# A change to a kernel

A Trainium2 kernel in Tile. Each change is traced through the code before it is run; then its result is given, and at the end why.

## The inputs

From the reference program:

~~~python
D_MODEL = 1024
BATCH = 1
SEQ = 512
DEPTH = 2
DEC_BATCH = 8
DEC_SEQ = 4
PAST_LEN = 2048
PAGE_SIZE = 128
MIX_WIDTH = D_MODEL
GDN_HEADS = 4
GDN_HEAD_DIM = (MIX_WIDTH // 2) // GDN_HEADS
GDN_KEY = GDN_HEADS * GDN_HEAD_DIM
GDN_VAL = GDN_HEADS * GDN_HEAD_DIM
CONV_WIDTH = 4
CONV_CH = 2 * GDN_KEY + GDN_VAL
GDN_CHUNK = 64
SWA_HEADS = 8
SWA_KV_HEADS = 2
SWA_WIDTH = MIX_WIDTH - GDN_VAL
SWA_HEAD_DIM = SWA_WIDTH // SWA_HEADS
SWA_GROUP = SWA_HEADS // SWA_KV_HEADS
SWA_KV_WIDTH = SWA_KV_HEADS * SWA_HEAD_DIM
WINDOW = 128
D_FF = 2816
EPS = 1e-6
L2_EPS = 1e-6
OFF_Z = CONV_CH
OFF_B = OFF_Z + GDN_VAL
OFF_A = OFF_B + GDN_HEADS
OFF_SQ = OFF_A + GDN_HEADS
OFF_SK = OFF_SQ + SWA_WIDTH
OFF_SV = OFF_SK + SWA_KV_WIDTH
IN_COLS = OFF_SV + SWA_KV_WIDTH
kernel_name = "hymba_gdn_swa_sink_macaron_step"
~~~

The reference program's inputs, by name, type and shape:

~~~text
x_prompt: float32 [1, 512, 1024]
x_sample: float32 [8, 4, 1024]
state_gdn_conv: float32 [2, 8, 3, 1536]
state_gdn: float32 [2, 8, 4, 128, 128]
cache_swa_k: float32 [2, 8, 128, 2, 64]
cache_swa_v: float32 [2, 8, 128, 2, 64]
ffn1_norm: float32 [2, 1024]
ffn1_w_gate: float32 [2, 1024, 2816]
ffn1_w_up: float32 [2, 1024, 2816]
ffn1_w_down: float32 [2, 2816, 1024]
mix_norm: float32 [2, 1024]
w_in: float32 [2, 1024, 2824]
gdn_conv_w: float32 [2, 4, 1536]
gdn_a_log: float32 [2, 4]
gdn_dt_bias: float32 [2, 4]
gdn_out_norm: float32 [2, 128]
swa_sinks: float32 [2, 8]
swa_out_norm: float32 [2, 512]
w_out: float32 [2, 1024, 1024]
ffn2_norm: float32 [2, 1024]
ffn2_w_gate: float32 [2, 1024, 2816]
ffn2_w_up: float32 [2, 1024, 2816]
ffn2_w_down: float32 [2, 2816, 1024]
final_norm: float32 [1024]
~~~

## The kernel

This version passes the check below. Parts that the changes do not touch are left out, as marked.

~~~python
from contextlib import ExitStack
import concourse.bass as bass
import concourse.tile as tile
from concourse import mybir
from concourse._compat import with_exitstack
F32 = mybir.dt.float32
F32R = mybir.dt.float32r
U32 = mybir.dt.uint32
ACTF = mybir.ActivationFunctionType
ALU = mybir.AluOpType
AX = mybir.AxisListType
PSUM = bass.MemoryType.PSUM
DRAM = bass.MemoryType.DRAM
P = 128
NP = 512
NS = 32
NTOK = NP + NS
D = 1024
KD = D // P
DFF = 2816
NHID = DFF // P
HALVES = ((0, 256), (256, 288))
HT = NTOK // 2
T0, T1 = slice(0, HT), slice(HT, NTOK)
EPS = 1e-6
# ... lines 26 to 33 stand in the diff
NFIRST = 2
STEPS = 1
PRIO = dict(conv_states=3, gates=3, k_stream=2, inverse=0, chain=1, gate=3, q_stream=1, v_stream=1, gate_silu=1, kv_stream=0, swa_out=3, attention=2, samples=2, sample_attention=3, sample_states=3)
@with_exitstack
def kernel_body(
    ctx: ExitStack,
# ... lines 40 to 42 left out
    gdn_a_log, gdn_dt_bias, gdn_out_norm, swa_sinks, swa_out_norm, w_out,
    ffn2_norm, ffn2_w_gate, ffn2_w_up, ffn2_w_down, final_norm,
    y_prompt, y_sample, new_conv_p, new_gdn_p, new_k_p, new_v_p,
    new_conv_s, new_gdn_s, new_k_s, new_v_s,
):
    nc = tc.nc
# ... lines 49 to 55 stand in the diff
    small = ctx.enter_context(tc.tile_pool(name="small", bufs=2))
    acc_p = ctx.enter_context(tc.tile_pool(name="acc", bufs=4, space=PSUM))
    mx_p = ctx.enter_context(tc.tile_pool(name="mx", bufs=4, space=PSUM))
    dram_p = ctx.enter_context(tc.tile_pool(name="dram", bufs=1, space=DRAM))
    def slot(shape, name, dt=F32):
        return slot_p.tile(shape, dt, tag="s", name=name)
# ... lines 62 to 67 left out
    def sm(name, shape, bufs=1):
        return small.tile(list(shape), F32, tag=name, name=name, bufs=bufs)
# ... lines 70 to 77 left out
    def spawn(gen, lag=1):
        streams.append([gen, lag, PRIO[gen.__name__]])
    def pump(steps=1):
# ... lines 81 to 84 left out
        while steps > 0:
# ... lines 86 to 107 left out
    def cmask(name, shape=(P, P)):
        return const.tile(list(shape), F32, name=name)
    def sel(t, pattern, base, chan, fill, op=ALU.is_ge):
        pool.affine_select(out=t, in_=t, pattern=pattern, compare_op=op, fill=fill, base=base, channel_multiplier=chan)
# ... lines 112 to 114 left out
    ones = cmask("ones")
    pool.memset(ones, 1.0)
    mhalf = cmask("mhalf", (P, 8))
    pool.memset(mhalf, -0.5)
    def load_par_rows(l, eng):
        rows = slot([77, P], "prow")
        eng.dma_start(out=rows[0:8], in_=ffn1_norm[l].rearrange("(k p) -> k p", p=P))
        eng.dma_start(out=rows[8:16], in_=mix_norm[l].rearrange("(k p) -> k p", p=P))
        eng.dma_start(out=rows[16:24], in_=ffn2_norm[l].rearrange("(k p) -> k p", p=P))
        eng.dma_start(out=rows[24:72], in_=gdn_conv_w[l].rearrange("w (t p) -> (w t) p", p=P))
        eng.dma_start(out=rows[72:73], in_=gdn_out_norm[l:l + 1, :])
        eng.dma_start(
            out=rows[73:77].rearrange("t (g d) -> t g d", g=2),
            in_=swa_out_norm[l].rearrange("(g t d) -> t g d", g=2, t=4),
        )
        return rows
    def load_par(l, rows):
        ps = mx([P, 77], "ps_par")
        transpose(ps, rows)
        pt = const.tile([P, 77], F32, name=f"par{l}")
        act.copy(out=pt, in_=ps)
        gnw = const.tile([P, 1], F32, name=f"gnw{l}")
        dve.tensor_scalar(out=gnw, in0=pt[:, 72:73], scalar1=0.5 * P ** 0.5, scalar2=None, op0=ALU.mult)
        return dict(
            n1=pt[:, 0:8], nm=pt[:, 8:16], n2=pt[:, 16:24],
            conv=pt[:, 24:72].rearrange("p (w t) -> p t w", t=12),
            gnw=gnw, swn=pt[:, 73:77],
        )
    M = {}
    def mixer_constants():
        upper = cmask("upper")
        pool.memset(upper, 1.0)
        sel(upper, [[1, P]], 0, -1, 0.0)
# ... lines 148 to 153 stand in the diff
        def pair_mask(name, b, transposed=False, new=cmask):
            m = new(name)
            n = P // (2 * b)
            v = m.rearrange("p (n e c) -> p n e c", e=2, c=b)
            pool.memset(m, 0.0)
            w = v[:, :, 1 if transposed else 0, :]
            pool.memset(w, 1.0)
# ... lines 161 to 168 stand in the diff
            pool.memset(m, 1.0)
# ... lines 170 to 180 stand in the diff
        pool.tensor_tensor(out=upper4, in0=blk4, in1=upper, op=ALU.mult)
        negu4 = cmask("negu4")
        pool.tensor_scalar(out=negu4, in0=upper4, scalar1=-1.0, scalar2=-NEG, op0=ALU.add, op1=ALU.mult)
        seg32 = cmask("seg32", (P, 32))
# ... lines 185 to 208 stand in the diff
        gt = const.tile([P, 2, 17], F32, name=f"gate{l}")
# ... lines 210 to 224 stand in the diff
            dve.tensor_reduce(out=sks[:, gg:gg + 1], in_=pick, axis=AX.X, op=ALU.add)
        nea = const.tile([P, 17], F32, name=f"nea{l}")
        act.activation(out=nea, in_=gt[:, 0], func=ACTF.Exp)
        dve.tensor_scalar(out=nea, in0=nea, scalar1=-1.0, scalar2=None, op0=ALU.mult)
        p.update(nea=nea, dtb=gt[:, 1], sink=sk, sinks=sks)
# ... lines 230 to 232 left out
    td = [dram_p.tile([P, 256], F32, name=f"td{w}") for w in range(2)]
    def head_rows(t, h):
        return t.rearrange("(h c r) -> h c r", h=4, c=4)[h][:, 0:P * P].rearrange("c (j i) -> j c i", i=P)
    def diag(t):
# ... lines 237 to 243 stand in the diff
            self.blk = {b: [] for b in BLOCKS}
            self.xh, self.xl, self.stage, self.sq = [], [], 0, None
            self.seen = 0
        def split(self, k, half):
            if half == 0:
                self.xh.append(slot([P, NTOK], "xh", F32R))
                self.xl.append(slot([P, NTOK], "xl", F32R))
            o, n = HALVES[half]
            self.split_half(k, half, x[k][:, o:o + n])
        def split_half(self, k, half, v):
            h, lo, w = self.xh[k], self.xl[k], self.nw[:, k:k + 1]
            o, n = HALVES[half]
            s = slice(o, o + n)
            act.activation(out=h[:, s], in_=v, func=ACTF.Copy, scale=w)
            dve.scalar_tensor_tensor(
                out=lo[:, s], in0=v, scalar=w, in1=h.bitcast(F32)[:, s], op0=ALU.mult, op1=ALU.subtract)
        def blocks(self, i):
            (a, v), (b, w) = ((x[k], self.nw[:, k:k + 1]) for k in (2 * i, 2 * i + 1))
            def part(name, t, sc):
                hl = slot([P, 2, HT], "xhl", F32R)
                h, lo = hl[:, 0], hl[:, 1]
                if sc is None:
                    act.copy(out=h, in_=t)
                    dve.tensor_tensor(out=lo, in0=t, in1=h.bitcast(F32), op=ALU.subtract)
                else:
                    act.activation(out=h, in_=t, func=ACTF.Copy, scale=sc)
# ... lines 270 to 288 stand in the diff
            per = 2 if half == 0 else 1
            for k0 in range(0, KD, 8 if half == 0 else 1):
                ps = [mx([P, per, n], "ps_x") for _ in range(4 if half == 0 else 1)]
                ks = range(k0, k0 + per * len(ps))
                at = [ps[(k - k0) // per][:, (k - k0) % per] for k in ks]
                for c in cs:
                    for k in ks:
                        t = rows[c][k // 4]
                        m = t.shape[0]
                        transpose(at[k - k0][:, c * P - o:c * P - o + m], t[:, (k % 4) * P:(k % 4 + 1) * P])
                if self.nw is None:
                    self.first_gain()
                for k in ks:
                    (act.copy if k % 2 else dve.tensor_copy)(out=x[k][:, o:o + n], in_=at[k - k0])
                    if half and k % 2:
                        self.blocks(k // 2)
        def first_gain(self):
            ps = acc([P, KD], "ps_n1")
            transpose(ps, n1)
            self.nw = const.tile([P, KD], F32, name="n1t")
            act.copy(out=self.nw, in_=ps)
        def first_sums(self, rows):
            st = self.st = sm("st", (P, 5), 2)
            sq = sm("ss0", (P, 5, 2))
            pool.memset(sq, 0.0)
            for c, (t, u) in enumerate(rows):
                for i, v in enumerate((t, u)):
# ... lines 316 to 331 left out
        def tile(self, k):
            xk = x[k] if self.src is None else self.src[k]
            if self.seven:
                if k % 2:
                    self.blocks(k // 2)
            elif self.nw is not None:
                self.split(k, 0)
                self.split(k, 1)
            s2 = slot([P, NTOK], "sq")
            act.activation(out=s2, in_=xk, func=ACTF.Square)
            if self.sq is None:
                self.sq = s2
            else:
                self.seen += 1
                eng = dve if self.seen == self.n - 1 else pool
                eng.tensor_tensor(out=self.sq, in0=self.sq, in1=s2, op=ALU.add)
# ... lines 348 to 371 left out
        def advance(self):
            if self.stage == 0:
                self.sums()
            elif self.stage == 1:
                self.spread()
                for f in waiting:
                    f()
                waiting.clear()
    class Final:
# ... lines 381 to 387 left out
        def tile(self, k):
            self.norm.tile(k)
            if k:
                self.turn(k - 1)
        def turn(self, k):
# ... lines 393 to 401 left out
            self.y.append(y)
        def finish(self):
            self.norm.sums()
            self.turn(KD - 1)
            st = self.norm.st
            yp = y_prompt[0].rearrange("(c p) (k f) -> k p c f", p=P, f=P)
            for k in range(KD):
# ... lines 409 to 411 left out
                elif k % 4 == 1:
                    for c in range(4):
                        act.activation(out=y[:, c], in_=y[:, c], func=ACTF.Copy, scale=st[:, c:c + 1])
# ... lines 415 to 423 left out
    def when(norm, f):
        if norm.stage == 2:
            f()
# ... lines 427 to 516 stand in the diff
            hi, lo = w[k // 4]
            for a, b in ((hi, rh), (hi, rl), (lo, rh)):
                pe.matmul(ps, a[:, k % 4], b, start=(k == 0 and a is hi and b is rh), stop=(k == kn - 1 and a is lo))
                pump(STEPS)
    def project(w, rhs, kn, evac, late=0):
        if not late:
            for i, (o, n) in enumerate(HALVES):
                ps = acc([P, n], "ps_d")
                mm3(ps, w, rhs, o, n, range(kn), kn)
                evac(i, o, n, ps)
            return
        pss = [acc([P, n], "ps_d") for o, n in HALVES]
        for ks in (range(kn - late), range(kn - late, kn)):
            for i, (o, n) in enumerate(HALVES):
                mm3(pss[i], w, rhs, o, n, ks, kn)
        for i, (o, n) in enumerate(HALVES):
            evac(i, o, n, pss[i])
    def scaled_evac(norm, dst, rb=None):
        def evac(i, o, n, ps):
            when(norm, lambda: dve.tensor_tensor(
                out=dst[:, o:o + n], in0=ps, in1=norm.rb[:, o:o + n], op=ALU.mult))
        return evac
    def mm7(ps, w, blk, ks=range(4), start=False):
        hi, lo = w
        for k in ks:
            rh, rl = blk[k]
            for i, (a, b) in enumerate(((hi, rh), (hi, rl), (lo, rh))):
                pe.matmul(ps, a[:, k], b, start=start and k == 0 and i == 0, stop=k == 3 and i == 2,
                          skip_group_check=not start)
                pump(STEPS)
    def gate_up(norm, first):
# ... lines 548 to 594 stand in the diff
        return g, u
    tail = []
    def ffn(norm, nxt, after=None, before_last=None):
        for h0, kn in HID:
            hh, hlo = [], []
            for j in range(h0, h0 + kn):
                g, u = gate_up(norm, j == 0)
                th = slot([P, NTOK], "th")
                act.activation(out=th, in_=g, func=ACTF.Tanh, scale=0.5)
                dve.scalar_tensor_tensor(out=th, in0=th, scalar=1.0, in1=g, op0=ALU.add, op1=ALU.mult)
                dve.tensor_tensor(out=th, in0=th, in1=u, op=ALU.mult)
                def parts(th=th):
                    a = slot([P, NTOK], "hh", F32R)
                    b = slot([P, NTOK], "hl", F32R)
                    act.copy(out=a, in_=th)
                    dve.tensor_tensor(out=b, in0=th, in1=a.bitcast(F32), op=ALU.subtract)
                    hh.append(a)
                    hlo.append(b)
                tail.append(parts)
            for f in tail:
                f()
# ... lines 616 to 627 stand in the diff
                after()
                after = None
    def mixer_loads(l, p, pre):
        cst = []
        for c0 in range(0, 12, 4):
            cst.append(slot([24, 4 * P], "cst"))
            nc.sync.dma_start(out=cst[-1], in_=state_gdn_conv[l].rearrange("s w c -> (s w) c")[:, c0 * P:(c0 + 4) * P])
        wba = sm("wba", (P, KD, NS))
        pool.memset(wba, 0.0)
        nc.sync.dma_start(out=wba[:, :, 0:8], in_=w_in[l][:, 2048:2056].rearrange("(k p) c -> p k c", p=P))
        dve.tensor_tensor(out=wba[:, :, 0:8], in0=wba[:, :, 0:8], in1=bc(p["nm"], 2, 8), op=ALU.mult)
        pre.update(cst=cst, wba=wba)
    def mixer(l, p, norm, nxt, pre):
        xt = (norm.xh, norm.xl)
        upper, upper4, pm = M["upper"], M["upper4"], M["pm"]
        F = {}
        heads = [{} for _ in range(4)]
        kqs = sm("kqs", (P, 2, P))
        vs = mat("vs")
        cstt = sm("cstt", (P, 12, 24))
        qe = sm("qe", (P, 17))
        O = [None] * KD
        def ready(*names):
            while not all(n in F for n in names):
                yield 1
        def conv_states():
            for i in range(3):
                ps = mx([P, 4, 24], "ps_cst")
                for c in range(4):
                    transpose(ps[:, c], pre["cst"][i][:, c * P:(c + 1) * P])
                    yield 0
                act.copy(out=cstt[:, 4 * i:4 * i + 4], in_=ps)
# ... lines 660 to 750 left out
        def conv_dense(w, ct):
            cin = slot([P, SLOT], "cin")
            samp = cin[:, 515:571].rearrange("p (s r) -> p s r", r=7)
            pool.memset(cin[:, 0:3], 0.0)
            def evac(i, o, n, ps):
                def f():
                    rb = norm.rb
                    dve.tensor_tensor(out=cin[:, 3 + o:3 + o + 256], in0=ps[:, 0:256], in1=rb[:, o:o + 256], op=ALU.mult)
                    if i:
                        dve.tensor_tensor(
                            out=samp[:, :, 3:7], in0=ps[:, 256:288].rearrange("p (s t) -> p s t", t=4),
                            in1=rb[:, NP:NTOK].rearrange("p (s t) -> p s t", t=4), op=ALU.mult)
                when(norm, f)
            project(w, xt, KD, evac)
            return cin
# ... lines 766 to 788 left out
        def conv_rows(cni, ct):
# ... lines 790 to 798 left out
            if F["cn", kind][1] == 4:
                cs = slice(kind * 4 * P, (kind + 1) * 4 * P)
# ... lines 801 to 803 left out
        def kfactors(d, ss, cols, n):
            a, kn = sm("rs_a", (P, n), 4), sm("kn", (P, n), 6)
# ... lines 806 to 855 left out
        def q_stream(h, cin):
# ... lines 857 to 864 left out
            qeps(qe[:, 0:16].rearrange("p (c h) -> p h c", h=4)[:, h], (yield from tsq(ch, 4))[1])
            yield from ready(("NT", h))
# ... lines 867 to 870 left out
            for c in range(4):
                dve.scalar_tensor_tensor(
                    out=d["E"][:, c], in0=ps[:, c], scalar=d["kn"][:, c:c + 1], in1=d["E"][:, c], op0=ALU.mult, op1=ALU.mult)
            F["QK", h] = 1
        def v_stream(h, cin):
            d = heads[h]
            vf = slot([P, NP], "vf")
            cni = conv(cin, 8 + h, vf, vs[:, 32 * h:32 * h + 32])
            F["v", h] = 1
            yield LAG["vconv"]
            yield from conv_rows(cni, 8 + h)
            yield from ready(("NT", h))
            ps = mx([P, 4, P], "ps_v")
            for c, s in enumerate(chunks(vf)):
# ... lines 885 to 889 left out
        def spread(out, t, b):
            n = P // b
            dve.tensor_tensor(
                out=out.rearrange("p c (n i) -> p c n i", i=b), in0=bc(t, 2, n),
                in1=bc(M["bd"][b].rearrange("p (n i) -> p n i", i=b), 1, 4), op=ALU.mult)
        def inverse():
            yield from ready(*(("NT", h) for h in range(4)))
            NT = [heads[h]["NT"] for h in range(4)]
            nb, tb, tt = (slot([P, 16, 16], n) for n in ("nb", "tb", "tt"))
            nc.sync.dma_start(out=nb, in_=diag(nd))
            pool.tensor_copy(out=tb, in_=M["eye16"])
            NM = []
            for h in range(4):
                NM.append(slot([P, 4, P], "NM"))
                pool.tensor_tensor(out=NM[h], in0=NT[h], in1=bc(M["pmt"][16], 1, 4), op=ALU.mult)
            yield LAG["nb"]
            for i in range(1, 16):
                pr = mat("pr", (P, i, i)) if i * i <= P else slot([P, i, i], "pr")
                dve.tensor_tensor(
                    out=pr, in0=bc(nb[:, 0:i, i], 1, i), in1=tb[:, 0:i, 0:i].rearrange("p j c -> p c j"), op=ALU.mult)
                dve.tensor_reduce(out=tb[:, i, 0:i], in_=pr, axis=AX.X, op=ALU.add)
                if i in (6, 10, 13):
                    yield LAG["t"]
            pool.tensor_copy(out=tt, in_=tb.rearrange("p i c -> p c i"))
            T = []
            for w, t in enumerate((tb, tt)):
                nc.sync.dma_start(out=td[w], in_=t.rearrange("p i c -> p (i c)"))
                T.append(slot([P, 16, 16], "T16"))
                nc.sync.dma_start(
                    out=T[w], in_=td[w].rearrange("(q n) (i c) -> n i q c", n=8, i=16))
            yield LAG["T0"]
            T, tt = T
            Tt = [slot([P, 4, P], "Tt") for _ in range(4)]
            for h in range(4):
                spread(Tt[h], tt[:, 4 * h:4 * h + 4], 16)
            for w, b in enumerate((16, 32)):
                ps = mx([P, 16, b], "ps_Y")
                for q in range(16):
                    pe.matmul(ps[:, q], NM[q // 4][:, q % 4], T[:, q], start=True, stop=True)
                    yield -LAG["load"]
                Y = slot([P, 16, b], "Y")
                act.copy(out=Y, in_=ps)
                if w == 0:
                    for h in range(4):
                        pool.tensor_tensor(out=NM[h], in0=NT[h], in1=bc(M["pmt"][32], 1, 4), op=ALU.mult)
# ... lines 935 to 959 left out
                T = T2[0]
# ... lines 961 to 1014 left out
        def chain():
# ... lines 1016 to 1019 left out
            for c in range(4):
                col = [slice(4 * c + h, 4 * c + h + 1) for h in range(4)]
                cs = slice(c * P, (c + 1) * P)
# ... lines 1023 to 1130 left out
            dve.scalar_tensor_tensor(out=QK, in0=ps[:, 1], scalar=d["kn"], in1=E, op0=ALU.mult, op1=ALU.mult)
# ... lines 1132 to 1138 left out
            dve.tensor_tensor(out=T2t, in0=NT, in1=M["pmt"][1], op=ALU.mult)
# ... lines 1140 to 1170 left out
                pool.tensor_tensor(out=um[i], in0=bc(u, 1, 4), in1=bc(M["smask"][:, 4 * i:4 * i + 4], 2, P), op=ALU.mult)
# ... lines 1172 to 1197 left out
        W = {}
# ... lines 1199 to 1226 left out
        def softmax(A, sinkcols):
            n = A.shape[1]
            mxv, nm, ls, es = (sm(q, (P, n), 3) for q in ("smx", "snm", "sls", "ses"))
# ... lines 1230 to 1239 left out
        def attention():
# ... lines 1241 to 1244 left out
            def scores(i):
                n, gg = divmod(i, 2)
# ... lines 1247 to 1299 left out
        def sample_attention():
# ... lines 1301 to 1319 left out
            for gg in range(2):
# ... lines 1321 to 1330 left out
                nw = sm("nw", (P, 4, 8), 2)
                dve.tensor_tensor(out=nw, in0=ps.rearrange("p (s t) -> p t s", t=4), in1=bc(M["own_s"], 1, 4), op=ALU.mult)
# ... lines 1333 to 1345 left out
                dve.tensor_tensor(out=pn, in0=a[:, 0, 0:4], in1=M["tmod"], op=ALU.mult)
                dve.tensor_tensor(out=a[:, 0, 0:4], in0=a[:, 0, 0:4], in1=pn, op=ALU.subtract)
                pw[gg] = sm("pw", (P, 8, 4), 2)
                dve.tensor_tensor(out=pw[gg], in0=bc(pn, 1, 8), in1=bc(M["own_s"], 2, 4), op=ALU.mult)
# ... lines 1350 to 1377 left out
        def emit_o(k, o, half):
# ... lines 1379 to 1381 left out
            cs = slice(HALVES[half][0], sum(HALVES[half]))
# ... lines 1383 to 1385 left out
        def swa_out():
            yield from ready("attn", "sattn")
            on = Norm(None, oswa, 1.0 / 512, 4)
            for hh in range(4):
                on.tile(hh)
# ... lines 1391 to 1394 left out
            for hh in range(4):
                dve.scalar_tensor_tensor(
                    out=oswa[hh], in0=oswa[hh], scalar=p["swn"][:, hh:hh + 1], in1=on.rb, op0=ALU.mult, op1=ALU.mult)
            for half in range(2):
                yield from ready(("gate", 2 * half))
                for hh in range(4):
                    emit_o(hh, oswa[hh], half)
        def gate_silu(h, z):
            th = slot([P, NTOK], "zth")
            act.activation(out=th, in_=z, func=ACTF.Tanh, scale=0.5)
# ... lines 1405 to 1418 left out
        for name in ORDER.split():
            if name == "|":
                drain(lambda: all((n, h) in F for n in ("T", "QK", "VI") for h in range(4)))
                continue
# ... lines 1423 to 1436 stand in the diff
                    spawn(gates(), LAG["t"])
            elif kind == "sq":
                if r8 is None:
                    r8 = slot([P, NTOK], "r8")
                    act.activation(out=r8, in_=norm.rb, func=ACTF.Copy, scale=0.125)
# ... lines 1442 to 1454 stand in the diff
            x[k] = slot([P, NTOK], "x")
            nc.sync.dma_start(out=x[k], in_=xd[k])
        def out_half(w, q, half):
            o, n = HALVES[half]
            ps = acc([P, n], "ps_d")
            mm3(ps, w, ([a[0] for a in O], [a[1] for a in O]), o, n, range(KD), KD)
            xv = x[q][:, o:o + n]
            dve.tensor_tensor(out=xv, in0=ps, in1=xv, op=ALU.add)
        for q0, q1 in ((0, NFIRST), (NFIRST, KD)):
# ... lines 1464 to 1475 stand in the diff
    for l in range(depth):
# ... lines 1477 to 1482 stand in the diff
        n = P if c < 4 else NS
        rows.append([slot([n, 512], "xtok") for _ in range(2)])
        for i in range(2):
            fs = slice(512 * i, 512 * i + 512)
            nc.sync.dma_start(
                out=rows[c][i],
                in_=x_prompt[0, c * P:(c + 1) * P, fs] if c < 4 else x_sample.rearrange("s t d -> (s t) d")[:, fs])
# ... lines 1490 to 1518 stand in the diff
        ffn(n2, norm)
    norm.finish()
_INS = ['x_prompt', 'x_sample', 'state_gdn_conv', 'state_gdn', 'cache_swa_k', 'cache_swa_v',
        'ffn1_norm', 'ffn1_w_gate', 'ffn1_w_up', 'ffn1_w_down', 'mix_norm', 'w_in', 'gdn_conv_w',
        'gdn_a_log', 'gdn_dt_bias', 'gdn_out_norm', 'swa_sinks', 'swa_out_norm', 'w_out',
        'ffn2_norm', 'ffn2_w_gate', 'ffn2_w_up', 'ffn2_w_down', 'final_norm']
def kernel(**inputs):
# ... lines 1526 to 1528 left out
    from concourse import mybir as _mybir
    from concourse.bass_utils import run_bass_kernel_spmd as _run
    nc = _bacc.Bacc("TRN2", target_bir_lowering=False, num_devices=1)
    arrays, args = {}, []
    for name in _INS:
        a = _np.ascontiguousarray(inputs[name])
        arrays[f"in_{name}_dram"] = a
        args.append(nc.dram_tensor(f"in_{name}_dram", a.shape, _mybir.dt.from_np(a.dtype), kind="ExternalInput").ap())
# ... lines 1537 to 1539 left out
    for i, shape in enumerate(outs):
        args.append(nc.dram_tensor(f"out_{i}_dram", shape, _mybir.dt.float32, kind="ExternalOutput").ap())
# ... lines 1542 to 1545 left out
~~~

## The check

Each version is built for the chip and then run in the instruction-level simulator with its race detector on. The run must end, and the outputs must be finite and agree with the reference within bounds. A version can fail by a data race, a semaphore race, a deadlock, NaN or inf, wrong values, a read of memory that it has not written, or a refusal by the build. The simulator fills memory that was never written with NaN and refuses most reads of bytes that still belong to an earlier tile. Tile gives a tile its slot at its first write; tiles of one tag take their slots in the order in which the code first writes them, while other ready work may be reordered; a deadlock over slots is found when the kernel is built. The race detector takes semaphore waits and drains, with what follows from them, as order. Queue order serves between TensorE's matmuls and transposes, except in the row-tile case below; on another engine it does not order a compute instruction's write after an earlier compute instruction's read, whatever the distance. It also counts as data races, when nothing orders them, two engines on one PSUM bank and 32-partition quadrant, reads included; two matmuls from different row tiles of one tiling mode into one bank and quadrant; and two Pool instructions in which different Q7 cores both read or both write the same 16 partitions, the cores being counted from each operand's start partition. A wait on an engine's compute instruction covers its earlier compute instructions. Most reads of SBUF or PSUM bytes last written under another tensor's name are refused, padding included.

## Change 1, to the kernel above

~~~diff
--- before.py
+++ after.py
@@ -26,8 +26,8 @@
 NEG = -1e30
 SLOT = 571
 NSLOT = 62
-NW = 6
-AHEAD = 3
+NRAW = 8
+NW = 8
 NMAT = 16
 LAG = dict(t=20, kconv=30, qconv=72, vconv=86, nb=176, T0=62, inv=32, chain=31, chunk=4, gate=170, turn=3, values=1, attn=40, s1=32, ss=48, load=2, E=60, x=61)
 ORDER = "k0 k1 k2 k3 sk sv sq0 sq1 sq2 sq3 v0 v1 v2 v3 q0 q1 q2 q3 z0 z1 | z2 z3"
@@ -49,7 +49,7 @@
     depth = w_in.shape[0]
     pe, act, dve, pool = nc.tensor, nc.scalar, nc.vector, nc.gpsimd
     const = ctx.enter_context(tc.tile_pool(name="const", bufs=1))
-    raw_p = ctx.enter_context(tc.tile_pool(name="raw", bufs=4))
+    raw_p = ctx.enter_context(tc.tile_pool(name="raw", bufs=NRAW))
     w_p = ctx.enter_context(tc.tile_pool(name="w", bufs=NW))
     slot_p = ctx.enter_context(tc.tile_pool(name="slot", bufs=NSLOT))
     mat_p = ctx.enter_context(tc.tile_pool(name="mat", bufs=NMAT))
@@ -148,6 +148,7 @@
         lower = cmask("lower")
         pool.memset(lower, 1.0)
         sel(lower, [[-1, P]], 0, 1, 0.0)
+        yield
         slower = cmask("slower")
         pool.memset(slower, 1.0)
         sel(slower, [[-1, P]], -1, 1, 0.0)
@@ -161,8 +162,14 @@
             sel(w, [[-2 * b, n], [0, b]], 0 if transposed else -b, 1, 0.0)
             sel(w, [[2 * b, n], [0, b]], b - 1 if transposed else 2 * b - 1, -1, 0.0)
             return m
-        pm = {b: pair_mask(f"pm{b}", b) for b in (1, 2)}
-        pmt = {b: pair_mask(f"pmt{b}", b, True) for b in (1, 16, 32)}
+        yield
+        pm, pmt, bd = {}, {}, {}
+        for b in (1, 2):
+            pm[b] = pair_mask(f"pm{b}", b)
+            yield
+        for b in (1, 16, 32):
+            pmt[b] = pair_mask(f"pmt{b}", b, True)
+            yield
         def block_mask(b):
             m = cmask(f"bd{b}")
             v = m.rearrange("p (n c) -> p n c", c=b)
@@ -170,11 +177,15 @@
             sel(v, [[-b, P // b], [0, b]], 0, 1, 0.0)
             sel(v, [[b, P // b], [0, b]], b - 1, -1, 0.0)
             return m
-        bd = {b: block_mask(b) for b in (4, 16, 32, 64)}
+        for b in (4, 16, 32, 64):
+            bd[b] = block_mask(b)
+            yield
+        yield
         fh, sh = cmask("fh", (P, 2)), cmask("sh", (P, 2))
         for i, b in enumerate((16, 32)):
             dve.tensor_reduce(out=sh[:, i:i + 1], in_=pair_mask(f"pmr{b}", b, new=mat), axis=AX.X, op=ALU.max)
         dve.tensor_scalar(out=fh, in0=sh, scalar1=-1.0, scalar2=1.0, op0=ALU.mult, op1=ALU.add)
+        yield
         blk4 = bd[4]
         v4 = blk4.rearrange("p (n c) -> p n c", c=4)
         upper4 = cmask("upper4")
@@ -185,24 +196,29 @@
         pool.tensor_copy(out=seg32, in_=v4[:, :, 0])
         smask = cmask("smask", (P, 8))
         dve.tensor_reduce(out=smask, in_=seg32.rearrange("p (h s) -> p s h", h=4), axis=AX.X, op=ALU.add)
+        yield
         own_s = cmask("own_s", (P, 8))
         pool.memset(own_s, 1.0)
         sel(own_s, [[-16, 8]], 0, 1, 0.0)
         sel(own_s, [[16, 8]], 15, -1, 0.0)
         own_h = cmask("own_h", (P, 4))
         dve.tensor_reduce(out=own_h, in_=ident.rearrange("p (s h t) -> p h s t", s=8, h=4), axis=AX.XY, op=ALU.add)
+        yield
         tsel = cmask("tsel", (P, 4))
         dve.tensor_reduce(out=tsel, in_=ident.rearrange("p (n t) -> p t n", t=4), axis=AX.X, op=ALU.add)
         tmod = cmask("tmod", (P, 4))
         for j in range(4):
             dve.tensor_reduce(out=tmod[:, j:j + 1], in_=tsel[:, j:4], axis=AX.X, op=ALU.add)
+        yield
         selba = cmask("selba", (P, 8))
         pool.memset(selba, 0.0)
         for q in range(4):
             sel(selba, [[-1, 8]], -32 * q, 1, 1.0, ALU.not_equal)
+        yield
         eye16 = cmask("eye16", (P, 16, 16))
         pool.memset(eye16, 0.0)
         sel(eye16, [[1, 16], [-1, 16]], 0, 0, 1.0, ALU.not_equal)
+        yield
         M.update(upper=upper, lower=lower, slower=slower, pm=pm, pmt=pmt, bd=bd, fh=fh, sh=sh, blk4=blk4, upper4=upper4, negu4=negu4,
                  seg32=seg32, smask=smask, own_s=own_s, own_h=own_h, tmod=tmod, selba=selba, eye16=eye16)
     def load_gate_par(l, p):
@@ -210,15 +226,15 @@
         sk = const.tile([P, 8], F32, name=f"sink{l}")
         sks = const.tile([P, 2], F32, name=f"sinks{l}")
         for w, src in enumerate((gdn_a_log, gdn_dt_bias)):
-            nc.gpsimd.dma_start(
+            nc.sync.dma_start(
                 out=gt[:, w, 0:16].rearrange("p (c h) -> p c h", c=4),
                 in_=bass.AP(src.tensor, src.offset + 4 * l, [[0, P], [0, 4], [1, 4]]),
             )
-            nc.gpsimd.dma_start(
+            nc.sync.dma_start(
                 out=gt[:, w, 16:17],
                 in_=bass.AP(src.tensor, src.offset + 4 * l, [[1, 4], [0, 32], [1, 1]]),
             )
-        nc.gpsimd.dma_start(out=sk, in_=bass.AP(swa_sinks.tensor, swa_sinks.offset + 8 * l, [[0, P], [1, 8]]))
+        nc.sync.dma_start(out=sk, in_=bass.AP(swa_sinks.tensor, swa_sinks.offset + 8 * l, [[0, P], [1, 8]]))
         pick = sm("pick", (P, 4))
         for gg in range(2):
             dve.tensor_tensor(out=pick, in0=sk[:, 4 * gg:4 * gg + 4], in1=M["own_h"], op=ALU.mult)
@@ -237,7 +253,7 @@
         return t.rearrange("(q r) -> q r", r=RB)[:, 0:16 * P].rearrange("q (j i) -> q j i", i=P)[:, :, 0:16]
     x = [slot([P, NTOK], "x") for _ in range(KD)]
     xd = dram_p.tile([KD, P, NTOK], F32, name="xd")
-    BLOCKS = ("a11", "a12", "a22", "s1", "ns2", "s3", "s4")
+    BLOCKS = ("a11", "a12", "a22", "s1", "s2", "s3", "ns4")
     class Norm:
         def __init__(self, nw, src=None, scale=1.0 / D, n=KD, seven=False):
             self.nw, self.src, self.scale, self.n, self.seven = nw, src, scale, n, seven
@@ -270,19 +286,23 @@
                     dve.scalar_tensor_tensor(
                         out=lo, in0=t, scalar=sc, in1=h.bitcast(F32), op0=ALU.mult, op1=ALU.subtract)
                 self.blk[name].append((h, lo))
+            if i == 0:
+                self.neg = sm("nnw", (P, KD), 2)
+                dve.tensor_scalar(out=self.neg, in0=self.nw, scalar1=-1.0, scalar2=None, op0=ALU.mult)
+            nv = self.neg[:, 2 * i:2 * i + 1]
             s, t = slot([P, 2, HT], "xs"), slot([P, 2, HT], "xs")
-            s1, ns2, s4, s3 = s[:, 0], s[:, 1], t[:, 0], t[:, 1]
+            s1, s2, ns4, s3 = s[:, 0], s[:, 1], t[:, 0], t[:, 1]
             part("a11", a[:, T0], v)
             part("a12", b[:, T0], w)
             act.activation(out=s1, in_=b[:, T1], func=ACTF.Copy, scale=w)
-            dve.scalar_tensor_tensor(out=s1, in0=a[:, T1], scalar=v, in1=s1, op0=ALU.mult, op1=ALU.add)
-            dve.scalar_tensor_tensor(out=ns2, in0=a[:, T0], scalar=v, in1=s1, op0=ALU.mult, op1=ALU.subtract)
+            dve.scalar_tensor_tensor(out=s1, in0=a[:, T1], scalar=v, in1=s1, op0=ALU.mult, op1=ALU.subtract)
+            part("s1", s1, None)
+            dve.scalar_tensor_tensor(out=s2, in0=a[:, T0], scalar=nv, in1=s1, op0=ALU.mult, op1=ALU.add)
+            dve.scalar_tensor_tensor(out=ns4, in0=b[:, T0], scalar=w, in1=s2, op0=ALU.mult, op1=ALU.add)
+            part("ns4", ns4, None)
+            part("s2", s2, None)
             pool.tensor_tensor(out=s3, in0=a[:, T0], in1=a[:, T1], op=ALU.subtract)
-            dve.scalar_tensor_tensor(out=s4, in0=b[:, T0], scalar=w, in1=ns2, op0=ALU.mult, op1=ALU.add)
-            part("s1", s1, None)
-            part("ns2", ns2, None)
             part("s3", s3, v)
-            part("s4", s4, None)
             part("a22", b[:, T1], w)
         def first(self, rows, half, cs):
             o, n = HALVES[half]
@@ -427,90 +447,110 @@
         else:
             waiting.append(f)
             norm.advance()
-    plan, raws, jobs, split = [], [], [], []
-    def load_raw(pieces):
-        raw = raw_p.tile([P, KD, P], F32, tag="raw", name="raw")
-        for sl, src in pieces:
-            nc.sync.dma_start(out=sl(raw), in_=src)
-        return raw
+    PROD, CONV = 1.5, 0.75
+    FIRST_LOAD, CHAIN = 10.0, 7.0
+    plan, events, uses = [], [], []
+    state = dict(now=0.0, seq=0, raw=0, w=0, load=0.0)
     def split_part(v):
         hi, lo = (w_p.tile([P, 4, P], F32R, tag=n, name=n) for n in ("whi", "wlo"))
         hi, lo = hi[:, 0:v.shape[1]], lo[:, 0:v.shape[1]]
         act.copy(out=hi, in_=v)
         dve.tensor_tensor(out=lo, in0=v, in1=hi.bitcast(F32), op=ALU.subtract)
         return hi, lo
-    def queue_pair(wg, wu):
-        b11, b21 = wg[:, 0::2], wg[:, 1::2]
-        b12, b22 = wu[:, 0::2], wu[:, 1::2]
-        T = {}
-        def total(n, in0, in1, op):
-            T[n] = slot([P, 4, P], "wt")
-            pool.tensor_tensor(out=T[n], in0=in0, in1=in1, op=op)
-        def third():
-            total("t3", b22, b12, ALU.subtract)
-            total("t4", b21, T["nt2"], ALU.add)
-            return split_part(T["nt2"])
-        total("t1", b12, b11, ALU.subtract)
-        total("nt2", T["t1"], b22, ALU.subtract)
-        jobs.extend([lambda: split_part(b11), lambda: split_part(b21), third, lambda: split_part(T["t1"]),
-                     lambda: split_part(T["t3"]), lambda: split_part(b22), lambda: split_part(T["t4"])])
-    def take():
-        if not raws:
-            return False
-        if raws[0][1] == "pair":
-            if len(raws) < 2:
-                return False
-            (wg, _), (wu, _) = raws.pop(0), raws.pop(0)
-            queue_pair(wg, wu)
-        else:
-            raw, kn = raws.pop(0)
-            for k in range(0, kn, 4):
-                jobs.append(lambda v=raw[:, k:min(k + 4, kn)]: split_part(v))
-        return True
-    def ahead(loads, splits):
-        while plan and len(raws) < loads:
-            pieces, kn = plan.pop(0)
-            raws.append((load_raw(pieces), kn))
-        while len(split) < splits and (jobs or take()):
-            split.append(jobs.pop(0)())
-        if len(jobs) < 3:
-            take()
-    def next_half(here=AHEAD):
-        ahead(2, 1)
-        w = split.pop(0)
-        ahead(3, here)
-        return w
-    def next_w(here=1, kn=KD):
-        w = [next_half(0) for _ in range(0, kn, 4)]
-        ahead(3, 2 * here)
-        return w
+    def due(at, f):
+        events.append((at, state["seq"], f))
+        state["seq"] += 1
+    def half(steps, at):
+        raw, n = [], steps[0][0][0][1]
+        def load(pieces, add):
+            def f():
+                if not add:
+                    raw.append(raw_p.tile([P, 4, P], F32, tag="raw", name="raw"))
+                for (sl, k), src in pieces:
+                    if add:
+                        nc.gpsimd.dma_start(out=sl(raw[0][:, 0:k]), in_=src, accum_op=ALU.add)
+                    else:
+                        nc.sync.dma_start(out=sl(raw[0][:, 0:k]), in_=src)
+            return f
+        for i, (pieces, use, lead) in enumerate(steps):
+            use += at
+            entry = []
+            uses.append((use, entry))
+            def cut(entry=entry, k=pieces[0][0][1], last=i == len(steps) - 1):
+                entry.append(split_part(raw[0][:, 0:k]))
+                if last:
+                    raw.clear()
+            due(use - lead - FIRST_LOAD if i == 0 else use - lead - CHAIN, load(pieces, i > 0))
+            due(use - lead, cut)
+    def all_halves():
+        at = 0.0
+        for entry in plan:
+            if entry[0] == "pair":
+                b11, b21, b12, b22 = ([((lambda r: r, 4), v)] for v in entry[1:])
+                c = CHAIN + 0.1
+                u = [PROD * i for i in range(7)]
+                l4 = 3.0
+                l2 = l4 + c - (u[6] - u[4])
+                l1 = l2 + c - (u[4] - u[2])
+                l0 = l1 + c - (u[2] - u[0])
+                half([(b11, u[0], l0), (b12, u[2], l1), (b22, u[4], l2), (b21, u[6], l4)], at)
+                half([(b21, u[1], 3.5)], at)
+                half([(b22, u[3], 3.5 + c - (u[5] - u[3])), (b12, u[5], 3.5)], at)
+                at += 7 * PROD
+            else:
+                for pieces in entry[1]:
+                    half([(pieces, 0.0, 4.5)], at)
+                    at += CONV * pieces[0][0][1]
+        events.sort(key=lambda e: e[:2])
+        uses.sort(key=lambda e: e[0])
+    chores = []
+    def chore():
+        if chores:
+            try:
+                next(chores[0])
+            except StopIteration:
+                chores.pop(0)
+    def next_half():
+        chore()
+        use, entry = uses.pop(0)
+        while events and events[0][0] <= use:
+            events.pop(0)[2]()
+        return entry.pop()
+    def prefetch(t):
+        while events and events[0][0] <= uses[0][0] + t:
+            events.pop(0)[2]()
+    def next_w(kn=KD):
+        return [next_half() for _ in range(0, kn, 4)]
     def cols(w, c0):
-        return [(lambda r: r, w[:, c0:c0 + P].rearrange("(k p) c -> p k c", p=P))], KD
+        v = w[:, c0:c0 + P].rearrange("(k p) c -> p k c", p=P)
+        return "tile", [[((lambda r: r, 4), v[:, k:k + 4])] for k in range(0, KD, 4)]
     HID = ((0, 6), (6, 6), (12, 6), (18, 4))
     def plan_ffn(wg, wu, wd):
         for h0, kn in HID:
             for j in range(h0, h0 + kn):
-                for w in (wg, wu):
-                    plan.append((cols(w, j * P)[0], "pair"))
+                g, u = (w[:, j * P:(j + 1) * P].rearrange("(k e p) c -> e p k c", e=2, p=P) for w in (wg, wu))
+                plan.append(("pair", g[0], g[1], u[0], u[1]))
             for q in range(KD):
-                plan.append(([(lambda r, kn=kn: r[:, 0:kn],
-                               wd[h0 * P:(h0 + kn) * P, q * P:(q + 1) * P].rearrange("(k p) c -> p k c", p=P))], kn))
+                v = wd[h0 * P:(h0 + kn) * P, q * P:(q + 1) * P].rearrange("(k p) c -> p k c", p=P)
+                plan.append(("tile", [[((lambda r: r, min(4, kn - k)), v[:, k:min(k + 4, kn)])] for k in range(0, kn, 4)]))
     def plan_mixer(l):
         win, wo = w_in[l], w_out[l]
         first = dict(q=0, k=512, v=1024, z=1536)
         for name in ORDER.replace("|", "").split():
             kind, h = name.rstrip("0123"), int(name[-1]) if name[-1] in "0123" else 0
             if kind == "sq":
-                plan.append(([(lambda r, gg=gg: r[:, :, 64 * gg:64 * gg + 64],
-                               win[:, c0:c0 + 64].rearrange("(k p) c -> p k c", p=P))
-                              for gg, c0 in ((gg, 2056 + 256 * gg + 64 * h) for gg in range(2))], KD))
+                vs = [win[:, c0:c0 + 64].rearrange("(k p) c -> p k c", p=P)
+                      for c0 in (2056 + 256 * gg + 64 * h for gg in range(2))]
+                plan.append(("tile", [[((lambda r, gg=gg: r[:, :, 64 * gg:64 * gg + 64], 4), vs[gg][:, k:k + 4])
+                                       for gg in range(2)] for k in range(0, KD, 4)]))
             else:
                 plan.append(cols(win, dict(sk=2568, sv=2696)[kind] if kind in ("sk", "sv") else first[kind] + h * P))
         for q in range(KD):
             cs = slice(q * P, (q + 1) * P)
-            plan.append(([(lambda r: r[:, 4:8], wo[0:512, cs].rearrange("(k p) c -> p k c", p=P))] + [
-                (lambda r, gg=gg: r[64 * gg:64 * gg + 64, 0:4],
-                 wo[512 + 256 * gg:768 + 256 * gg, cs].rearrange("(t d) c -> d t c", d=64)) for gg in range(2)], KD))
+            plan.append(("tile", [
+                [((lambda r, gg=gg: r[64 * gg:64 * gg + 64], 4),
+                  wo[512 + 256 * gg:768 + 256 * gg, cs].rearrange("(t d) c -> d t c", d=64)) for gg in range(2)],
+                [((lambda r: r, 4), wo[0:512, cs].rearrange("(k p) c -> p k c", p=P))]]))
     def mm3(ps, w, rhs, o, n, ks, kn):
         for k in ks:
             rh, rl = rhs[0][k][:, o:o + n], rhs[1][k][:, o:o + n]
@@ -548,47 +588,38 @@
         bk = norm.blk
         g, u = slot([P, NTOK], "g"), slot([P, NTOK], "u")
         pb, pa, pd = (acc([P, HT], n) for n in ("ps_b", "ps_a", "ps_d"))
-        def plus(out, ps):
-            dve.tensor_tensor(out=out, in0=ps, in1=out, op=ALU.add)
+        def less(out, ps):
+            dve.tensor_tensor(out=out, in0=out, in1=ps, op=ALU.subtract)
         def scale(t, part):
-            pool.tensor_tensor(out=t[:, part], in0=t[:, part], in1=norm.rb[:, part], op=ALU.mult)
+            dve.tensor_tensor(out=t[:, part], in0=t[:, part], in1=norm.rb[:, part], op=ALU.mult)
         if first:
-            w1, w2, w3, w4 = (next_half(0) for _ in range(4))
-            ahead(3, 2)
+            w1, w2, w3 = (next_half() for _ in range(3))
             for ks in (range(3), range(3, 4)):
                 mm7(pb, w1, bk["a11"], ks, start=True)
                 mm7(pa, w2, bk["a12"], ks, start=True)
-                mm7(pd, w4, bk["s1"], ks, start=True)
-            act.copy(out=g[:, T0], in_=pb)
-            plus(g[:, T0], pa)
-            act.copy(out=u[:, T1], in_=pd)
-            norm.advance()
-            mm7(pb, w3, bk["ns2"])
-            act.copy(out=u[:, T0], in_=pb)
-            w5, w6 = next_half(), next_half()
-            mm7(pd, w6, bk["s4"])
-            plus(u[:, T0], pd)
-            norm.advance()
-            scale(g, T0)
-            mm7(pb, w5, bk["s3"])
-            plus(u[:, T1], pb)
+                mm7(pd, w3, bk["s1"], ks, start=True)
         else:
             mm7(pb, next_half(), bk["a11"], start=True)
-            act.copy(out=g[:, T0], in_=pb)
+        act.copy(out=g[:, T0], in_=pb)
+        if not first:
             mm7(pa, next_half(), bk["a12"], start=True)
-            plus(g[:, T0], pa)
-            scale(g, T0)
+        dve.tensor_tensor(out=g[:, T0], in0=pa, in1=g[:, T0], op=ALU.add)
+        if not first:
             for f in tail:
                 f()
             tail.clear()
-            mm7(pb, next_half(), bk["ns2"])
-            act.copy(out=u[:, T0], in_=pb)
             mm7(pd, next_half(), bk["s1"], start=True)
-            act.copy(out=u[:, T1], in_=pd)
-            mm7(pb, next_half(), bk["s3"])
-            plus(u[:, T1], pb)
-            mm7(pd, next_half(), bk["s4"])
-            plus(u[:, T0], pd)
+        act.copy(out=u[:, T1], in_=pd)
+        norm.advance()
+        mm7(pd, next_half(), bk["ns4"])
+        act.copy(out=u[:, T0], in_=pd)
+        norm.advance()
+        if norm.stage == 2:
+            scale(g, T0)
+        mm7(pb, next_half(), bk["s2"])
+        less(u[:, T0], pb)
+        mm7(pb, next_half(), bk["s3"])
+        less(u[:, T1], pb)
         scale(u, slice(0, NTOK))
         mm7(pb, next_half(), bk["a22"])
         dve.tensor_tensor(out=g[:, T1], in0=pb, in1=norm.rb[:, T1], op=ALU.mult)
@@ -616,12 +647,14 @@
             tail.clear()
             last = h0 + kn == NHID
             if last and before_last is not None:
+                while chores:
+                    chore()
                 before_last()
             for q in range(KD):
                 def evac(i, o, n, ps, q=q):
                     xv = x[q][:, o:o + n]
                     dve.scalar_tensor_tensor(out=xv, in0=ps, scalar=0.25, in1=xv, op0=ALU.mult, op1=ALU.add)
-                project(next_w(1, kn), (hh, hlo), kn, evac, late=1 if q == 0 else 0)
+                project(next_w(kn), (hh, hlo), kn, evac, late=1 if q == 0 else 0)
                 if last:
                     nxt.tile(q)
             if after is not None:
@@ -1423,14 +1456,14 @@
             if name in ("sk", "sv"):
                 t = "kfe" if name == "sk" else "vfe"
                 W[t] = slot([P, NTOK], t)
-                project(next_w(1), xt, KD, scaled_evac(norm, W[t]))
+                project(next_w(), xt, KD, scaled_evac(norm, W[t]))
                 if len(W) == 2:
                     spawn(kv_stream(), 2 * LAG["t"])
                 continue
             kind, h = name[:-1], int(name[-1])
             if kind in conv_of:
                 off, stream = conv_of[kind]
-                cin = conv_dense(next_w(1), off // P + h)
+                cin = conv_dense(next_w(), off // P + h)
                 spawn(stream(h, cin), LAG["t"])
                 if name == "k0":
                     gates_dense()
@@ -1442,13 +1475,13 @@
                 sqt[h] = slot([P, NTOK], "sqt")
                 def evac(i, o, n, ps, dst=sqt[h]):
                     dve.tensor_tensor(out=dst[:, o:o + n], in0=ps, in1=r8[:, o:o + n], op=ALU.mult)
-                project(next_w(1), xt, KD, evac)
+                project(next_w(), xt, KD, evac)
                 if None not in sqt:
                     W["sq"] = sqt
                     F["sq"] = 1
             else:
                 z = slot([P, NTOK], "z")
-                project(next_w(1), xt, KD, scaled_evac(norm, z))
+                project(next_w(), xt, KD, scaled_evac(norm, z))
                 spawn(gate_silu(h, z))
         drain(lambda: all(("O", k, 0) in F for k in range(KD)))
         for k in range(KD):
@@ -1464,12 +1497,12 @@
             ws = {}
             if q0 == 0:
                 for q in range(q0, q1):
-                    ws[q] = next_w(1)
+                    ws[q] = next_w()
                     out_half(ws[q], q, 0)
                 drain(lambda: all(("O", k, 1) in F for k in range(KD)))
             for q in range(q0, q1):
                 if q0:
-                    ws[q] = next_w(1)
+                    ws[q] = next_w()
                     out_half(ws[q], q, 0)
                 out_half(ws.pop(q), q, 1)
                 nxt.tile(q)
@@ -1477,6 +1510,7 @@
         plan_ffn(ffn1_w_gate[l], ffn1_w_up[l], ffn1_w_down[l])
         plan_mixer(l)
         plan_ffn(ffn2_w_gate[l], ffn2_w_up[l], ffn2_w_down[l])
+    all_halves()
     n1 = slot([KD, P], "n1")
     rows = []
     for c in range(5):
@@ -1490,29 +1524,34 @@
         if c == 0:
             nc.sync.dma_start(out=n1, in_=ffn1_norm[0].rearrange("(k p) -> k p", p=P))
         if c == 1:
-            ahead(1, 0)
+            prefetch(-15.31)
     act.copy(out=ones[:, 0:1], in_=ones[:, 0:1])
     norm = Norm(None, seven=True)
     norm.first(rows, 0, (0, 1))
-    ahead(1, 1)
+    prefetch(-8.15)
     norm.first(rows, 1, (2, 3, 4))
     norm.first_sums(rows)
     par = []
     def later():
+        rows = [load_par_rows(l, nc.sync) for l in range(depth)]
         for l in range(depth):
-            par.append(load_par(l, load_par_rows(l, nc.gpsimd)))
-        mixer_constants()
+            yield
+            par.append(load_par(l, rows[l]))
+        rows.clear()
+        yield from mixer_constants()
         for l in range(depth):
             load_gate_par(l, par[l])
+            yield
         for l in range(depth):
             for src, dst in ((cache_swa_k, new_k_s), (cache_swa_v, new_v_s)):
-                nc.gpsimd.dma_start(
+                nc.scalar.dma_start(
                     out=dst[l, :, 0:124].rearrange("s j g d -> s (j g d)"),
                     in_=src[l, :, 4:128].rearrange("s j g d -> s (j g d)"))
+                yield
     for l in range(depth):
         nm = Norm(None)
         pre = {}
-        ffn(norm, nm, None if l else later, lambda: (mixer_loads(l, par[l], pre), setattr(nm, 'nw', par[l]['nm'])))
+        ffn(norm, nm, None if l else lambda: chores.append(later()), lambda: (mixer_loads(l, par[l], pre), setattr(nm, 'nw', par[l]['nm'])))
         n2 = Norm(par[l]["n2"], seven=True)
         mixer(l, par[l], nm, n2, pre)
         norm = Norm(par[l + 1]["n1"], seven=True) if l + 1 < depth else Final()
~~~

### Trace

1. The diff in order, no judgement yet.
 - Constants: `AHEAD` goes, `NRAW = 8`, `NW` 6 to 8; the `raw` pool takes `bufs=NRAW`. `NSLOT = 62` and `NMAT = 16` stay.
 - `mixer_constants`: yields added; `pm`, `pmt`, `bd` are filled in loops.
 - `load_gate_par`: five DMAs move from gpsimd to sync.
 - `BLOCKS` and `blocks`: signs change to s1, s2, ns4; new tile `nnw` in `small`.
 - Weight plan: timed events replace the job queue; raw tiles become `[P, 4, P]`; weight sums come from accumulating gpsimd DMAs; the `wt` slots go.
 - `gate_up`: new product order in banks `pb`, `pa`, `pd`; `less`; `scale` on DVE.
 - `next_w`, `prefetch`, chores: call sites; the cache copies move to the scalar queue.

2. Weight sums. `plan.append(("pair", g[0], g[1], u[0], u[1]))` unpacks as b11, b21, b12, b22. The first chain gives b11 at u0, b11+b12 at u2, b11+b12+b22 at u4, and all four at u6. The single is b21 at u1. The third gives b22 at u3 and b22+b12 at u5. Sorted uses are b11, b21, b11+b12, b22, b11+b12+b22, b12+b22, all.

3. Do the products still give the matrices? The blocks are s1 = a21-a22, s2 = s1-a11, ns4 = a12+s2, s3 = a11-a21.
 - U0 = s1(b11+b12) + ns4·b22 - a11·b11 - s2(b11+b12+b22). As s1-s2 = a11, it reduces to a11·b12 + a12·b22.
 - After s3, `pb` holds (a21-a22)b11 - a22(b12+b22). `less(u[:, T1], pb)` then gives a21·b12 + a22·b22.
 - Adding a22 times the full sum leaves a21·b11 + a22·b21 in `pb`.
 All four quadrants are right, and the `mm7` order matches step 2.

4. PSUM flags. `pb`, `pa` and `pd` each start once and later products accumulate. `pd` is read by `act.copy(out=u[:, T1], in_=pd)` and then receives ns4 without start; the has_written bits remain set because nothing else starts in that bank. HT = 272 columns is 1088 bytes, one bank. The subtraction takes one PSUM input, legal on DVE. Closed.

5. Could an accumulating DMA change a raw tile before its split? Cuts of the first chain fall at -15.3, -8.2, -1.1 and 6; the adds at -15.2, -8.1 and -1.0. For the third chain, the cut is at -3.1 and the add at -3.0. Each add is emitted after the preceding cut, so tile dependencies order its read-modify-write behind both split reads and the earlier load. GpSimd is the queue that may accumulate. Closed for the first, middle and last step alike.

6. Could the weight tags run out? Around use 0, cuts already made are at -15.3, -8.2, -3.1, -2 and -1.1, plus the next pair's at 10.5-15.3 = -4.8. That is 6 live pairs of 8. At use 3 the count is 5, and at 4.5 again 5. Raw tiles: three chains of this pair plus the next pair's early loads, below 8. No slot cycle appears here.

7. `nnw` is written at i == 0, reached first at k = 1, before any `nv` read; `self.nw` is set by `first_gain` or by par. In a first `gate_up`, two `advance` calls precede `scale`, as before the change. In later calls stage 2 makes `advance` idle. Closed.

8. Chores. `while chores: chore()` exhausts `later()` before `before_last`, which reads `par[l]`. `after` is queued after the first group, so `par` and `M` exist before the mixer. The `yield` in `mixer_constants` follows each complete tile write, and the helper definitions keep their names. Closed.

9. Space, since NW grows. `split_part` uses two tags of `[P, 4, P]` fp32, 2048 bytes each. Before: 6·2·2048 = 24576. After: 8·2·2048 = 32768. Raw: 4·4096 = 16384 before, 8·2048 = 16384 after. Removing `wt` frees nothing reserved, because those tiles shared tag `s`, whose 62 slots stay. Growth is 8192 bytes plus 64 for `nnw`. Is there room?

10. Large pools, bytes per partition. Tag `s` is at least `cin`, 571·4 = 2284, padded to 2304; times 62 = 142848. Raw 16384. Weights 32768. `mat`, at 512 each, 8192. Sum 200192. The Trainium skill's SBUF page gives 224 KiB active less 16 KiB of descriptor scratch, about 208 KiB. Left: about 12,600. The printed `Bacc` call names no other scratch size, and SWDGE is in use.

11. `const`, printed tiles only. Square masks of 512: ones, upper, lower, slower, two pm, three pmt, four bd, upper4, negu4 = 15, so 7680. `eye16` 1024. `seg32` 128. Nine small masks (mhalf, fh, sh, smask, own_s, own_h, tsel, tmod, selba) at 32 = 288. `n1t` 32. Per layer, twice: par 320, gnw 32, gate 160, sink 32, sinks 32, nea 96 = 672, so 1344. Sum 10496. `ident` is allocated in omitted lines and would add 512.

12. `small`, printed tiles only. `kqs` 1024, `cstt` 12·24·4 = 1152, `wba` 8·32·4 = 1024: 3200. `nw` and `pw`, 2·128 each: 512. `nnw` 64, `st` 64, `ss0` 64, `qe` 96, `pick` 32. Sum 4032, without kn, rs_a and the softmax vectors. Total: 200192 + 10496 + 4032 = 214720, above about 212,800 by about 1,900 and a lower bound.

13. Against the passing version: the same sum less 8256 is 206464, leaving about 6,400 for `ident`, kn, rs_a, softmax and the rest. This agrees with its passing. The 8 KiB growth uses up that margin; no printed constant shrinks to pay for it.

14. Weighing. Algebra, accumulating DMA order, PSUM groups and slot counts close. The space total exceeds the limit whatever the schedule, and it is met at build, before any simulation. The remaining doubt is whether the builder's actual limit or an omitted line gives more room. The forecast is a refusal by the build for lack of SBUF.

Verdict before the run: the build refuses it (chance of passing: 23 in 100).

### Result

The version was refused by the build.

~~~text
ValueError: Not enough space for pool "small" with 9.4375 kb per partition, max_allocated=0 in MemoryType.SB. There was 1.59375 kb per partition left
  Pool allocated at kernel.py:56
  line 1582, in kernel: kernel_body(tc, *args)
~~~

## Trying a fix

Steps 9 to 14 found this fault. The message gives pool "small" 9.4375 kb needed and 1.59375 kb left, so 7.84375 kb are missing. Step 9's raise of `NW` from 6 to 8 costs 8 kb over `whi` and `wlo`; `NRAW = 8` with the halved tiles costs nothing.

~~~diff
--- before.py
+++ after.py
@@ -28,5 +28,5 @@
 NSLOT = 62
 NRAW = 8
-NW = 8
+NW = 6
 NMAT = 16
 LAG = dict(t=20, kconv=30, qconv=72, vconv=86, nb=176, T0=62, inv=32, chain=31, chunk=4, gate=170, turn=3, values=1, attn=40, s1=32, ss=48, load=2, E=60, x=61)
~~~

Going back to 6 frees 8 kb, so 9.59375 kb stand against 9.4375 kb. Recounted from the leads, steady pairs hold at most 6 splits. At a seam between tiles and pairs a seventh split can wait for an earlier matmul, and few splits are cut before one that is used sooner, so no slot cycle is expected. Left are a miscounted slot order and a hidden second fault in the new weight path. Chance of passing: 77 in 100.

The patched version passed the check.

The run confirms that the space fault is gone and that 6 buffers per tag cause no deadlock or race here; it was not run on a chip. The patch cures the fault and gives up the two extra split pairs, while the new weight path stays. The forecast's peak of 6 was not measured. `NSLOT = 58` would free 9216 bytes, since `wt` is gone, but its slot order is untested.

## Why change 1 failed

SBUF pools are reserved together, per partition, whatever the schedule makes of them. The rule that they must all fit comes from the message; the Trainium skill's SBUF page gives the limit of about 208 KiB. Before the change, `small` needed 9600 bytes with 9824 free, a margin of 224. The whole growth, `nnw` included, is 8256 bytes. With `nnw` kept and `NW = 6`, the margin is 160.

On a chip. The build refuses this version, so no program exists and nothing reaches a chip.

The trace in hindsight. Steps 9 to 13 decided it, and they hold: 8192 + 64 bytes of growth against a passing total that left little.

With 1632 bytes left before `small`, `const` comes to 11008 under a limit of about 212,800, which is the printed 10496 plus 512 for `ident`. `small` holds 5632 more than step 12 summed.

The open doubt of step 14, whether the builder allows more room, is settled. Step 13 left the use of its margin of about 6,400 bytes to tiles that it had not summed; they take 6144, leaving 224.

The refused build stopped at allocation, and no simulation tested the closings of steps 3 to 8. The patched version passed the whole check, which bears out their outcome for that version, though no run tested one of them alone. Step 6 counted against 8 split pairs, and the patched version ran with 6.

To carry over. When a change raises the `bufs` of a pool with several tags, count the added slots for every tag that takes its `bufs` from the pool, and total in bytes all SBUF pools that are open together against the limit. Tiles removed from a shared tag pay nothing back unless its slot count is lowered too or the removed tile was the largest of the tag, which sets the slot size.
